# A change to a kernel

A Trainium2 kernel in raw Bass. Each change is traced through the code before it is run; then its result is given, and at the end why.

## The inputs

From the reference program:

~~~python
D_MODEL = 1024
BATCH = 1
SEQ = 1024
DEPTH = 1
HEAD_DIM = 64
N_HEADS_A = 8
N_HEADS_B = 8
N_HEADS = N_HEADS_A + N_HEADS_B
D_MIX = N_HEADS * HEAD_DIM
D_A = N_HEADS_A * HEAD_DIM
D_B = N_HEADS_B * HEAD_DIM
KV_RANK_A = 128
N_KV_A = 2
R_A = N_HEADS_A // N_KV_A
N_IDX_HEADS = 8
IDX_DIM = 64
TOPK_A = 256
N_KV_B = 2
R_B = N_HEADS_B // N_KV_B
D_KV_B = N_KV_B * HEAD_DIM
CMP_BLOCK = 32
CMP_STRIDE = 16
SLC_BLOCK = 64
N_SLC = 16
WINDOW = 512
N_BUCKETS = 32
MAX_DISTANCE = 1024
Q_BLOCK_A = 128
Q_BLOCK_B = 64
EPS = 1e-6
NEG_INF = -1e30
FORCE_BONUS = 1e4
ATTN_SCALE = HEAD_DIM ** -0.5
IDX_SCALE = IDX_DIM ** -0.5
IDX_W_SCALE = N_IDX_HEADS ** -0.5
PROJ_SIZES = (
    D_A, KV_RANK_A, N_IDX_HEADS * IDX_DIM, IDX_DIM, N_IDX_HEADS, D_A,
    D_B, D_KV_B, D_KV_B, D_KV_B, D_KV_B, D_KV_B, D_KV_B, N_HEADS_B * 3, D_B,
)
D_IN = sum(PROJ_SIZES)
PROJ_SPLITS = tuple(int(v) for v in np.cumsum(PROJ_SIZES)[:-1])
kernel_name = 'hybrid_dsa_nsa_parallel_heads'
def setup_inputs(seed: int = 0) -> dict:
    key = jax.random.key(seed)
    ks = jax.random.split(key, 24)
    f32 = jnp.float32
    def nrm(k, shape, scale):
        return jax.random.normal(k, shape, f32) * scale
    def gain(k, shape):
        return 1.0 + 0.01 * jax.random.normal(k, shape, f32)
    return {
        'x': nrm(ks[0], (BATCH, SEQ, D_MODEL), 1.0),
        'rel_bias': nrm(ks[1], (N_BUCKETS, N_HEADS), 0.5),
        'norm_g': gain(ks[2], (DEPTH, D_MODEL)),
        'w_in': nrm(ks[3], (DEPTH, D_MODEL, D_IN), D_MODEL ** -0.5),
        'b_gate_b': nrm(ks[4], (DEPTH, N_HEADS_B * 3), 0.1),
        'kv_norm_a': gain(ks[5], (DEPTH, KV_RANK_A)),
        'w_kv_up_a': nrm(ks[6], (DEPTH, KV_RANK_A, 2 * N_KV_A * HEAD_DIM), KV_RANK_A ** -0.5),
        'q_norm_a': gain(ks[7], (DEPTH, HEAD_DIM)),
        'k_norm_a': gain(ks[8], (DEPTH, HEAD_DIM)),
        'q_norm_b': gain(ks[9], (DEPTH, HEAD_DIM)),
        'k_norm_cmp': gain(ks[10], (DEPTH, HEAD_DIM)),
        'k_norm_slc': gain(ks[11], (DEPTH, HEAD_DIM)),
        'k_norm_win': gain(ks[12], (DEPTH, HEAD_DIM)),
        'cmp_pos_k': nrm(ks[13], (DEPTH, CMP_BLOCK, HEAD_DIM), 0.2),
        'cmp_pos_v': nrm(ks[14], (DEPTH, CMP_BLOCK, HEAD_DIM), 0.2),
        'w_cmp_k1': nrm(ks[15], (DEPTH, CMP_BLOCK * HEAD_DIM, HEAD_DIM), (CMP_BLOCK * HEAD_DIM) ** -0.5),
        'w_cmp_k2': nrm(ks[16], (DEPTH, HEAD_DIM, HEAD_DIM), HEAD_DIM ** -0.5),
        'w_cmp_v1': nrm(ks[17], (DEPTH, CMP_BLOCK * HEAD_DIM, HEAD_DIM), (CMP_BLOCK * HEAD_DIM) ** -0.5),
        'w_cmp_v2': nrm(ks[18], (DEPTH, HEAD_DIM, HEAD_DIM), HEAD_DIM ** -0.5),
        'w_out': nrm(ks[19], (DEPTH, D_MIX, D_MODEL), D_MIX ** -0.5),
    }
def setup_inputs(seed=0):
    import zlib
    import numpy as np
    out = dict(_drawn_inputs(seed))
    spreads = {}
    factors = {'norm_g': 8.0,
     'b_gate_b': 8.0,
     'kv_norm_a': 8.0,
     'q_norm_a': 8.0,
     'k_norm_a': 8.0,
     'q_norm_b': 8.0,
     'k_norm_cmp': 28.185,
     'k_norm_slc': 8.0,
     'k_norm_win': 8.0,
     'cmp_pos_k': 8.0,
     'cmp_pos_v': 6.607}
    for name, (base, spread) in spreads.items():
        noise = np.random.default_rng([zlib.crc32(name.encode()), seed]).standard_normal(out[name].shape)
        drawn = base * np.exp(spread * noise) if base else spread * noise
        out[name] = __import__('jax').numpy.asarray(drawn.astype(out[name].dtype))
    for name, factor in factors.items():
        out[name] = (out[name] * factor).astype(out[name].dtype)
    return out
~~~

## The kernel

This version passes the check below. Parts that the changes do not touch are left out, as marked.

~~~python
import math
from contextlib import ExitStack
import numpy as np
# ... lines 4 to 9 stand in the diff
ACT = mybir.ActivationFunctionType
AX = mybir.AxisListType
P = 128
D = 1024
L = 1024
NT = L // P
KT = D // P
HD = 64
NH = 8
NG = 2
# ... lines 20 to 22 left out
N_SEL = NT - T_SEL
WIN = 512
WB = WIN // P
CMP_BLOCK, CMP_STRIDE = 32, 16
N_C = (L - CMP_BLOCK) // CMP_STRIDE + 1
N_BUCKETS, MAX_DISTANCE = 32, 1024
# ... lines 29 to 34 stand in the diff
REP = 32
CM = 2 * 63
CLINE = CMP_STRIDE * CM
CY = N_C + (NT - 1) * (P // CMP_STRIDE)
SEL_W = [P * (i + 1) for i in SEL_TILES]
SEL_OFF = [sum(SEL_W[:n]) for n in range(N_SEL + 1)]
SEL_TOT = SEL_OFF[-1]
# ... lines 42 to 68 left out
def hybrid_layer(nc, x, rel_bias, norm_g, w_in, b_gate_b, kv_norm_a, w_kv_up_a, q_norm_a, k_norm_a, q_norm_b,
                 k_norm_cmp, k_norm_slc, k_norm_win, cmp_pos_k, cmp_pos_v, w_cmp_k1, w_cmp_k2, w_cmp_v1,
                 w_cmp_v2, w_out, c_line, c_cline, c_eye, c_bits, c_bitsi, c_rows, c_seen, out):
    ctx = ExitStack()
    with ctx:
        def sb(name, shape, dt=F32):
            return ctx.enter_context(nc.sbuf_tensor(name, shape, dt))
# ... lines 76 to 95 stand in the diff
        qbT = r_qk[:, 6144:10240].rearrange("p (m t) -> p m t", m=NH // 2)
        ksT = r_qk[:, 10240:12288].rearrange("p (g t) -> p g t", g=NG)
        kwT = r_qk[:, 12288:14336].rearrange("p (g t) -> p g t", g=NG)
# ... lines 99 to 104 stand in the diff
        vw = sb("vw", [P, NT, NG * HD])
        selmask = sb("selmask", [P, SEL_TOT], BF16)
        r_y = sb("r_y", [P, 2 * (LINE + CLINE)])
        oh = r_y[0:N_BUCKETS + 1, 0:LINE + CLINE]
        lines = r_y[0:2 * NH, LINE + CLINE:2 * (LINE + CLINE)]
        score = r_y[:, 0:SEL_TOT]
        tie = r_y[:, SEL_TOT:SEL_TOT + 512].bitcast(BF16)
        unsel = r_y[:, SEL_TOT + 512:SEL_TOT + 1024].bitcast(BF16)
        ties_to = r_y[:, SEL_TOT + 1024:SEL_TOT + 2048]
        mark = [tie, unsel]
        soft = r_y[:, 0:4096].rearrange("p (b c) -> p b c", b=4)
# ... lines 116 to 124 stand in the diff
        bits = sb("bits", [P, N_BITS])
        bitsi = sb("bitsi", [P, N_BITS], I32)
        small = sb("small", [P, 12 * N_SEL])
        rows = small[:, 0 * N_SEL:1 * N_SEL]
        seen = sb("seen", [P, 1])
        rel = sb("rel", [N_BUCKETS + 1, 2 * NH])
        gx = sb("gx", [P, KT])
        gain = sb("gain", [P, 7])
        G_QA, G_KA, G_QB, G_KC, G_KS, G_KW, G_CKV = range(7)
# ... lines 134 to 137 left out
        kc = r_qk[0:N_C, 2752:3008].rearrange("p (g two d) -> p g two d", g=NG, two=2)
# ... lines 139 to 143 left out
        ssq = sb("ssq", [P, 3, NH])
# ... lines 145 to 147 left out
        kcT = sb("kcT", [P, NG, HD])
# ... lines 149 to 157 left out
        need = small[:, 10 * N_SEL:11 * N_SEL]
        thr = small[:, 11 * N_SEL:12 * N_SEL]
        nmax = sb("nmax", [P, 4, NH])
        rsum = sb("rsum", [P, 4, NH])
        rinv = sb("rinv", [P, NH])
        ps = ctx.enter_context(nc.psum_tensor("ps", [P, 8, BANK], F32))
        s_first = sem("s_first")
# ... lines 165 to 170 stand in the diff
        s_gp = sem("s_gp")
        s_sqx = sem("s_sqx")
        s_rx = sem("s_rx")
        s_h = sem("s_h")
        s_ht = sem("s_ht")
        s_hact = sem("s_hact")
        s_hdve = sem("s_hdve")
        s_pr = sem("s_pr")
        s_pre = sem("s_pre")
        s_sc = sem("s_sc")
        s_relu = sem("s_relu")
        s_acc = sem("s_acc")
# ... lines 183 to 190 left out
        s_tre = sem("s_tre")
# ... lines 192 to 213 left out
        s_yt = sem("s_yt")
        s_yta = sem("s_yta")
        s_ytd = sem("s_ytd")
# ... lines 217 to 238 stand in the diff
        units += [("qiT", cb, half) for cb in range(4) for half in range(2)]
# ... lines 240 to 270 stand in the diff
                trs_before_cmp = sum(what == "tr" for what, _ in stage_order)
                stage_order.append(("compress", 0))
                waiting.append((u, tr_no[("kc", 0)]))
            while waiting and waiting[0][0] <= u - LAG:
                stage_order.append(("tr", waiting.pop(0)[1]))
            if units[u][:2] in tr_no:
                waiting.append((u, tr_no[units[u][:2]]))
        stage_order += [("tr", m) for _, m in waiting]
# ... lines 279 to 336 left out
        for half in range(2):
# ... lines 338 to 346 left out
        def _(sp):
            for dst, src in first_loads:
                sp.dma_start(dst, src).then_inc(s_first, 16)
            for t in range(NT):
                sp.dma_start(x_in[:, t, :], x[0, t * P:(t + 1) * P, :]).then_inc(s_x[t], 16)
            def load_chunk(c):
# ... lines 353 to 367 stand in the diff
                        for dst, src in const_loads:
                            sp.dma_start(dst, src).then_inc(s_const, 16)
                if c == 1:
                    sp.wait_ge(s_linesb, N_LINE)
# ... lines 372 to 385 stand in the diff
                        sp.dma_start(strip[b * REP:(b + 1) * REP, :, c0:c1], src)\
                          .then_inc((s_bstrip if h0 else s_astrip)[n], 16)
            sp.wait_ge(s_qk, FIRST_A)
            sp.dma_start(wout[:, :, :], w_out[0].rearrange("(k p) c -> p k c", p=P)).then_inc(s_wo, 16)
            sp.wait_ge(s_lg, FIRST_A)
            sp.dma_start(x_res[:, :, :], x[0].rearrange("(t p) c -> p t c", p=P)).then_inc(s_xr, 16)
            for t in range(NT):
                sp.wait_ge(s_oadd, t + 1)
                sp.dma_start(out[0, t * P:(t + 1) * P, :], x_res[:, t, :]).then_inc(s_out, 16)
            sp.wait_ge(s_out, 16 * NT)
        @block.gpsimd
        def _(pool):
# ... lines 398 to 408 left out
            for n, col in enumerate((G_QA, G_QB)):
                nc.gpsimd.tensor_scalar(gain[:, col:col + 1], gain[:, col:col + 1], HD ** -0.5, None,
                                        ALU.mult).then_inc(s_ncst, 1)
                pool.wait_ge(s_ncst, n + 2)
            for n in range(2):
                pool.wait_ge(s_sqx, 4 * (n + 1))
                part = ssx[:, 4 * n:4 * n + 4]
                link(nc.gpsimd.tensor_scalar(part, part, 1.0 / D, EPS, ALU.mult, ALU.add))
                nc.gpsimd.tensor_tensor(part, part, minus_half[:, 0:4], ALU.pow).then_inc(s_rx, 1)
            def norm(n):
                kind, t = norms[n]
                if kind == "kc":
                    pool.wait_ge(s_cme, 4)
                else:
                    pool.wait_ge(s_pre, unit_no[("small" if kind == "ckv" else kind, t, 0)] + 1)
                if kind == "ckv":
# ... lines 425 to 436 stand in the diff
                if kind == "ckv":
                    nc.gpsimd.tensor_tensor(cols, cols, ss.to_broadcast([P, P]), ALU.mult).then_inc(s_nrm, 1)
                elif kind == "kc":
                    for two in range(2):
                        r = ss.unsqueeze(2).to_broadcast([N_C, NG, HD])
                        done = nc.gpsimd.tensor_tensor(kc[:, :, two, :], kc[:, :, two, :], r, ALU.mult)
                        if two == 0:
# ... lines 444 to 462 stand in the diff
                for n, i in enumerate(SEL_TILES):
# ... lines 464 to 475 stand in the diff
            nc.gpsimd.memset(winb[:, :], 0.0).then_inc(s_masks, 1)
            pool.wait_ge(s_masks, 2)
            nc.gpsimd.affine_select(out=eyeb[:, :], in_=eyeb[:, :], compare_op=ALU.not_equal, fill=1.0, base=0,
# ... lines 479 to 483 left out
        def _(act):
            sqo = [0]
            def squares(src, ss, w):
                if sqo[0] >= 2:
                    act.wait_ge(s_sqo, sqo[0] - 1)
                nc.scalar.activation(junk[0:src.shape[0], sqo[0] % 2, 0:w], src, ACT.Square,
                                     accum_out=ss).then_inc(s_sqo, 1)
                sqo[0] += 1
            for t in range(NT):
                act.wait_ge(s_x[t], 16)
                if t >= 2:
                    act.wait_ge(s_sqx, t - 1)
                nc.scalar.activation(square[t % 2], x_in[:, t, :], ACT.Square,
# ... lines 497 to 510 stand in the diff
            def unit(u):
                kind, a, half = units[u]
# ... lines 513 to 523 stand in the diff
                    squares(bank[:, 0:P], ssq[:, n % 3, 0:1], P)
# ... lines 525 to 561 stand in the diff
                bank = ps[:, 4 + m % 4, :]
                if kind == "ckvT":
                    nc.scalar.activation(ckvT[:, t * BANK:(t + 1) * BANK], bank, ACT.Copy,
                                         scale=gain[:, G_CKV:G_CKV + 1]).then_inc(s_tre, 1)
# ... lines 566 to 584 stand in the diff
                act.wait_ge(s_cme, 1)
                for v in range(2):
                    nc.scalar.activation(hid[:, v * NG:(v + 1) * NG, 0:N_C],
                                         ps[0:HD, 6:8, v * HD:v * HD + N_C],
                                         ACT.Gelu_apprx_tanh, bias=hid_c[:, v:v + 1]).then_inc(s_cme, 1)
                act.wait_ge(s_cmp, 2)
                n = norm_no[("kc", 0)]
                free_nat(n)
                src = ps[0:N_C, 6, :]
# ... lines 594 to 598 left out
                for two in range(2):
                    r = slice(two * HD, two * HD + N_C)
                    last = nc.scalar.activation(vc[r, :, two, :], ps[r, 6, P:2 * P].rearrange("p (g d) -> p g d", g=NG),
                                                ACT.Copy)
                last.then_inc(s_cme, 1)
            def score_relu(n):
                i, h = sjobs[n]
                act.wait_ge(s_sc, n + 1)
                if n >= 2:
                    act.wait_ge(s_acc, n - 1)
                w = P * (i + 1)
                nc.scalar.activation(relu[:, n % 2, 0:w],
                                     ps[:, 4 + 2 * (n % 2):6 + 2 * (n % 2), :].rearrange("p b c -> p (b c)")[:, 0:w],
                                     ACT.Relu, scale=HD ** -0.5).then_inc(s_relu, 1)
            for step in stage_order:
                what, n = step
                if what == "unit":
                    unit(n)
                elif what == "tr":
                    tr_out(n)
                elif what == "score":
# ... lines 620 to 625 stand in the diff
                if what == "qk":
                    br, i, h = jobs[n]
                    act.wait_ge(s_lg, n + 1)
                    s = set_no[set_of(jobs[n])]
                    if br == "c":
                        v = soft[:, n % 4, 0:BANK].rearrange("p (h c) -> p h c", h=NH)[:, :, 0:N_C]
# ... lines 632 to 644 left out
            for t in range(NT):
# ... lines 646 to 648 left out
                nc.scalar.activation(yT[:, t % 2, 0:4, :], ps[:, 4 + 2 * (t % 2), :].rearrange("p (k t) -> p k t", k=4),
                                     ACT.Copy).then_inc(s_yta, 1)
        @block.vector
        def _(dve):
# ... lines 653 to 657 left out
            for n, (m, at, cn) in enumerate(line_parts):
                dve.wait_ge(s_line, n + 1)
                nc.vector.tensor_copy(lines[0:m, at:at + cn], ps[0:m, n, 0:cn]).then_inc(s_linesb, 1)
# ... lines 661 to 671 stand in the diff
            dve.wait_ge(s_lined, 32)
            for n, (i, h) in enumerate(sjobs):
                o = SEL_OFF[i - T_SEL]
                w = P * (i + 1)
                y = score[:, o:o + w]
                dve.wait_ge(s_relu, n + 1)
                if h == 0:
                    nc.vector.tensor_scalar(y, relu[:, n % 2, 0:w], widx[:, i, h:h + 1], None, ALU.mult).then_inc(s_acc, 1)
                else:
                    dve.wait_ge(s_acc, n)
                    nc.vector.scalar_tensor_tensor(out=y, in0=relu[:, n % 2, 0:w], scalar=widx[:, i, h:h + 1], in1=y,
                                                   op0=ALU.mult, op1=ALU.add).then_inc(s_acc, 1)
            dve.wait_ge(s_acc, len(sjobs))
# ... lines 685 to 704 left out
            for n in range(N_SEL):
                y = score[:, SEL_OFF[n]:SEL_OFF[n + 1]]
                last = nc.vector.tensor_scalar(y, y, sgn[:, n:n + 1], None, ALU.mult)
# ... lines 708 to 760 left out
            def finish(s, k):
                br, i, g = sets[s]
                heads = slice(0, NH) if br == "c" else slice(g * HG, (g + 1) * HG)
                cols = slice(heads.start * HD, heads.stop * HD)
# ... lines 765 to 770 left out
                dst = o_acc[:, cols] if br == "c" else head_o[:, cols]
                if br == "c":
                    o_ps = ps[:, 6 + s % 2, :].rearrange("p (h d) -> p h d", h=NH)
                else:
                    o_ps = ps[:, 6 + s % 2, :].rearrange("p (h g d) -> p h g d", h=HG, g=NG)[:, :, g, :]
                dve.wait_ge(s_pv, k + 1)
                nc.vector.tensor_tensor(dst.rearrange("p (h d) -> p h d", h=nh), o_ps,
                                        r.unsqueeze(2).to_broadcast([P, nh, HD]), ALU.mult).then_inc(s_oe, 1)
# ... lines 779 to 784 stand in the diff
                    link(nc.vector.tensor_tensor(zy, zy, o_acc[:, cols], ALU.mult))
                if br == "a":
                    y_done[0] += 1
                    nc.vector.tensor_tensor(zy, zy, dst, ALU.mult).then_inc(s_y, 1)
# ... lines 789 to 791 left out
            for what, n in events:
                if what == "qk":
                    br, i, h = jobs[n]
# ... lines 795 to 806 left out
                    if br == "c":
                        c0 = (P // CMP_STRIDE) * (NT - 1 - i)
# ... lines 809 to 856 left out
        def _(pe):
            mm = nc.tensor.matmul
            pe.wait_ge(s_first, 16 * N_FIRST)
            pe.wait_ge(s_ncst, 1)
            for n, (m, at, cn) in enumerate(line_parts):
                lhs = rel[:, :] if m == 2 * NH else rel[:, NH:2 * NH]
                mm(ps[0:m, n, 0:cn], lhs, oh[:, at:at + cn], start=True, stop=True).then_inc(s_line, 1)
            pe.wait_ge(s_linesb, N_LINE)
            for c in range(2 * KT):
                half, k = divmod(c, KT)
# ... lines 867 to 879 stand in the diff
                    pe.wait_ge(s_pre, u - 3)
                if kind == "up":
                    if a == 0:
# ... lines 883 to 905 stand in the diff
                w = P * (i + 1)
                for b in range(0, w, BANK):
                    cn = min(BANK, w - b)
                    last = mm(ps[:, 4 + 2 * (n % 2) + b // BANK, 0:cn], qiT[r, h // 2, i * P:(i + 1) * P], kiT[r, b:b + cn],
                              start=True, stop=True)
                last.then_inc(s_sc, 1)
            def tr(m):
                kind, t = trs[m]
                if m >= 4:
                    pe.wait_ge(s_tre, m - 3)
                if m == 0:
                    pe.wait_ge(s_relu, len(sjobs))
                if m == trs_before_cmp:
                    pe.wait_ge(s_cme, 4)
                if kind == "ckvT":
                    pe.wait_ge(s_nrm, 4 * (t + 1))
                    for n in range(4):
                        last = nc.tensor.transpose(ps[:, 4 + m % 4, n * P:(n + 1) * P], ckv[:, 4 * t + n, :], eye[:, :])
                else:
                    n = norm_no[(kind, t)]
                    pe.wait_ge(s_nrm, n + 1)
                    if kind == "kc":
                        for g in range(NG):
# ... lines 929 to 935 stand in the diff
            def compress():
                pe.wait_ge(s_w[CH_W1 % 2], chunk_arrived(CH_W1))
                pe.wait_ge(s_pre, unit_no[("kcT", 1, 1)] + 1)
                pe.wait_ge(s_tre, trs_before_cmp)
                for v in range(2):
                    for j in range(CMP_BLOCK):
                        mm(ps[0:HD, 6, 256 + v:257 + v], w1[0:HD, v, j, :], posT[0:HD, v, j:j + 1], start=(j == 0),
                           stop=(j == CMP_BLOCK - 1))
                    for g in range(NG):
                        r = slice(g * HD, (g + 1) * HD)
                        for j in range(CMP_BLOCK):
                            last = mm(ps[0:HD, 6 + g, v * HD:v * HD + N_C], w1[r, v, j, :],
# ... lines 948 to 951 left out
                for v in range(2):
                    for g in range(NG):
                        for at in (0, HD)[0:1 + v]:
                            last = mm(ps[at:at + N_C, 6, (v * NG + g) * HD:(v * NG + g + 1) * HD],
# ... lines 956 to 969 left out
            for what, n in events:
                if what == "qk":
                    br, i, h = jobs[n]
# ... lines 973 to 1064 left out
~~~

## The check

Each version is built for the chip and then run in the instruction-level simulator with its race detector on. The run must end, and the outputs must be finite and agree with the reference within bounds. A version can fail by a data race, a semaphore race, a deadlock, NaN or inf, wrong values, a read of memory that it has not written, or a refusal by the build. The simulator fills memory that was never written with NaN and refuses most reads of bytes that still belong to an earlier tile. The race detector takes semaphore waits and drains, with what follows from them, as order. Queue order serves between TensorE's matmuls and transposes, except in the row-tile case below; on another engine it does not order a compute instruction's write after an earlier compute instruction's read, whatever the distance. It also counts as data races, when nothing orders them, two engines on one PSUM bank and 32-partition quadrant, reads included; two matmuls from different row tiles of one tiling mode into one bank and quadrant; and two Pool instructions in which different Q7 cores both read or both write the same 16 partitions, the cores being counted from each operand's start partition. A wait on an engine's compute instruction covers its earlier compute instructions. Most reads of SBUF or PSUM bytes last written under another tensor's name are refused, padding included.

## Change 1, to the kernel above

~~~diff
--- before.py
+++ after.py
@@ -4,6 +4,7 @@
 import concourse.bass as bass
 from concourse import mybir
 F32 = mybir.dt.float32
+F32R = mybir.dt.float32r
 BF16 = mybir.dt.bfloat16
 I32 = mybir.dt.int32
 ALU = mybir.AluOpType
@@ -29,6 +30,7 @@
 EPS = 1e-6
 NEG = -1e30
 BANK = 512
+CW = 256
 C_QA, C_CKV, C_QI, C_KI, C_WI, C_ZA = 0, 512, 640, 1152, 1216, 1224
 C_QB, C_KC, C_KS, C_GB, C_ZB, C_END = 1736, 2248, 2504, 3016, 3040, 3552
 LINE = L + P - 1
@@ -76,20 +78,24 @@
         def sem(name):
             return ctx.enter_context(nc.semaphore(name))
         line_dram = nc.dram_tensor("line_dram", (2 * NH, REP, LINE), F32, kind="Internal").ap()
+        z_dram = nc.dram_tensor("z_dram", (NT, P, D), F32, kind="Internal").ap()
         cline_dram = nc.dram_tensor("cline_dram", (NH, CLINE), F32, kind="Internal").ap()
-        r_big = sb("r_big", [P, 16384])
-        hT = r_big[:, 0:8192].rearrange("p (k t) -> p k t", k=KT)
-        wbuf = r_big[:, 8192:16384].rearrange("p (b k c) -> p b k c", b=2, k=KT)
-        strip_a = r_big[:, 0:8192].rearrange("p (h x) -> p h x", h=NH)
-        strip_b = r_big[:, 8192:16384].rearrange("p (h x) -> p h x", h=NH)
+        def overlay(n, *names):
+            views = []
+            for name in names[:-1]:
+                with nc.sbuf_tensor(name, [P, n], F32) as view:
+                    views.append(view)
+            return views + [sb(names[-1], [P, n])]
+        o_ht, o_strip_a = overlay(8192, "ht_hi", "strip_a")
+        hT_hi = o_ht[:, :].rearrange("p (k t) -> p k t", k=KT)
+        strip_a = o_strip_a[:, :].rearrange("p (h x) -> p h x", h=NH)
+        o_raw, o_parts, o_strip_b = overlay(8192, "w_raw", "w_parts", "strip_b")
+        wraw, wbuf = (o[:, :].rearrange("p (b part k c) -> p b part k c", b=2, part=2, k=KT) for o in (o_raw, o_parts))
+        strip_b = o_strip_b[:, :].rearrange("p (h x) -> p h x", h=NH)
         x_res = strip_b
-        r_z = sb("r_z", [P, 8192])
-        x_in = r_z[:, :].rearrange("p (t c) -> p t c", t=NT)
-        z = x_in
-        qiT = r_z[:, 0:4096].rearrange("p (m t) -> p m t", m=NH // 2)
-        kiT = r_z[:, 4096:5120]
-        relu = r_z[:, 5120:7168].rearrange("p (b c) -> p b c", b=2)
-        kcT_raw = r_z[:, 5120:7168].rearrange("p (b t) -> p b t", b=2)
+        o_x, o_lo, o_z = overlay(8192, "x_in", "ht_lo", "z")
+        x_in, z = (o[:, :].rearrange("p (t c) -> p t c", t=NT) for o in (o_x, o_z))
+        hT_lo = o_lo[:, :].rearrange("p (t k c) -> p t k c", t=NT, k=KT)
         r_qk = sb("r_qk", [P, 14336])
         qaT = r_qk[:, 0:4096].rearrange("p (m t) -> p m t", m=NH // 2)
         kaT = r_qk[:, 4096:6144].rearrange("p (g t) -> p g t", g=NG)
@@ -99,6 +105,10 @@
         wout = r_qk[:, 6144:14336].rearrange("p (k c) -> p k c", k=KT)
         ckv = r_qk[:, 0:1024].rearrange("p (t c) -> p t c", t=NT)
         ckvT = r_qk[:, 1024:2048]
+        kcT_raw = r_qk[:, 3072:5120].rearrange("p (b t) -> p b t", b=2)
+        kiT = r_qk[:, 4096:5120]
+        qiT = r_qk[:, 6144:10240].rearrange("p (m t) -> p m t", m=NH // 2)
+        relu = r_qk[:, 10240:12288].rearrange("p (b c) -> p b c", b=2)
         square = [r_qk[:, 6144 + 1024 * n:7168 + 1024 * n] for n in range(2)]
         va = sb("va", [P, NT, NG * HD])
         vs = sb("vs", [P, NT, NG * HD])
@@ -116,9 +126,11 @@
         probT = r_y[:, 4096:5632].rearrange("p (b c) -> p b c", b=3)
         head_o = r_y[:, 5632:6144]
         yT = r_y[:, 0:2048].rearrange("p (b k t) -> p b k t", b=2, k=KT)
-        nat = sb("nat", [P, 3, BANK])
-        strip_c = nat[:, 0:2, :].rearrange("p b c -> p (b c)")[:, 0:NH * CY].rearrange("p (h y) -> p h y", h=NH)
-        o_acc = nat[:, 2, :]
+        r_nat = sb("r_nat", [P, 3 * BANK])
+        nat = r_nat[:, 0:3 * CW].rearrange("p (b c) -> p b c", b=3)
+        z_out = r_nat[:, 2 * BANK:3 * BANK].rearrange("p (b c) -> p b c", b=2)
+        strip_c = r_nat[:, 0:NH * CY].rearrange("p (h y) -> p h y", h=NH)
+        o_acc = r_nat[:, 2 * BANK:3 * BANK]
         eye = sb("eye", [P, P])
         eyeb = r_y[:, 6144:6208].bitcast(BF16)
         winb = r_y[:, 6208:6272].bitcast(BF16)
@@ -165,6 +177,11 @@
         s_const = sem("s_const")
         s_x = [sem(f"s_x{t}") for t in range(NT)]
         s_w = [sem(f"s_w{b}") for b in range(2)]
+        s_whi = sem("s_whi")
+        s_wlo = sem("s_wlo")
+        s_kdup = sem("s_kdup")
+        s_zout = sem("s_zout")
+        s_zin = [sem(f"s_zin{t}") for t in range(NT)]
         s_line = sem("s_line")
         s_linesb = sem("s_linesb")
         s_lined = sem("s_lined")
@@ -217,22 +234,25 @@
         s_op = sem("s_op")
         s_oadd = sem("s_oadd")
         s_out = sem("s_out")
-        CH_IDX, CH_SMALL, CH_KV, CH_KC, CH_W1, CH_QB, CH_QA, CH_ZA, CH_ZB = range(9)
+        (CH_QI0, CH_QI1, CH_SMALL, CH_KS, CH_KW, CH_KC, CH_W1, CH_QB0, CH_QB1, CH_QA0, CH_QA1, CH_Z0, CH_Z1, CH_Z2,
+         CH_Z3) = range(15)
+        N_CHUNKS = 15
         w_src = w_in[0].rearrange("(k p) c -> p k c", p=P)
         w1_src = [w.rearrange("a (j d) c -> d (a j) c", d=HD) for w in (w_cmp_k1, w_cmp_v1)]
-        w1 = wbuf[:, CH_W1 % 2, :, :].rearrange("p k (f c) -> p (k f) c", f=4).rearrange(
-            "p j c -> p (j c)").rearrange("p (v j c) -> p v j c", v=2, j=CMP_BLOCK)
-        chunk_loads = {
-            CH_IDX: [(0, C_QI, 512)],
-            CH_SMALL: [(0, C_KI, 64), (64, C_KI, 64), (128, C_CKV, 128), (256, C_WI, 8), (264, C_GB, 24)],
-            CH_KV: [(0, C_KS, 512)],
-            CH_KC: [(0, C_KC, 256)],
-            CH_QB: [(0, C_QB, 512)],
-            CH_QA: [(0, C_QA, 512)],
-            CH_ZA: [(0, C_ZA, 512)],
-            CH_ZB: [(0, C_ZB, 512)],
-        }
+        w1 = wraw[:, CH_W1 % 2, :, :, :].rearrange("p part k c -> p (part k c)").rearrange(
+            "p (v j c) -> p v j c", v=2, j=CMP_BLOCK)
+        KI_AT, SMALL_AT, SMALL_W = 0, HD, P + NH + 3 * NH
+        first_col = {CH_QI0: C_QI, CH_QI1: C_QI + CW, CH_KS: C_KS, CH_KW: C_KS + CW, CH_KC: C_KC, CH_QB0: C_QB,
+                     CH_QB1: C_QB + CW, CH_QA0: C_QA, CH_QA1: C_QA + CW, CH_Z0: C_ZA, CH_Z1: C_ZA + CW, CH_Z2: C_ZB,
+                     CH_Z3: C_ZB + CW}
+        chunk_loads = {c: [(0, col, CW)] for c, col in first_col.items()}
+        chunk_loads[CH_SMALL] = [(KI_AT, C_KI, HD), (SMALL_AT, C_CKV, P), (SMALL_AT + P, C_WI, NH),
+                                 (SMALL_AT + P + NH, C_GB, 3 * NH)]
+        chunk_width = {c: CW for c in first_col} | {CH_SMALL: HD + SMALL_W}
         chunk_count = {c: len(v) for c, v in chunk_loads.items()} | {CH_W1: 4}
+        split_chunks = [c for c in range(N_CHUNKS) if c != CH_W1]
+        split_no = {c: n for n, c in enumerate(split_chunks)}
+        SPLIT_LAG = 3
         def chunk_arrived(c):
             return 16 * sum(chunk_count[n] for n in range(c % 2, c + 1, 2))
         units = []
@@ -240,31 +260,45 @@
         units += [("kiT", 0, half) for half in range(2)]
         units += [("small", t, 0) for t in range(NT)]
         N_EARLY = len(units)
-        units += [("kv", t, 0) for t in range(NT)]
+        units += [("ks", t, 0) for t in range(NT)]
+        units += [("kw", t, 0) for t in range(NT)]
         units += [("kcT", cb, half) for cb in range(2) for half in range(2)]
         units += [("up", t, 0) for t in range(NT)]
-        units += [("qb", t, 0) for t in range(NT)]
-        units += [("qa", t, 0) for t in range(NT)]
-        units += [("za", t, 0) for t in range(NT)]
-        units += [("zb", t, 0) for t in range(NT)]
+        for kind in ("qb0", "qb1", "qa0", "qa1", "z0", "z1", "z2", "z3"):
+            units += [(kind, t, 0) for t in range(NT)]
         unit_no = {u: n for n, u in enumerate(units)}
-        CHUNK_OF = {"qiT": CH_IDX, "kiT": CH_SMALL, "small": CH_SMALL, "kv": CH_KV, "kcT": CH_KC, "qb": CH_QB,
-                    "qa": CH_QA, "za": CH_ZA, "zb": CH_ZB}
-        norms = [("ckv", t) for t in range(NT)] + [("kv", t) for t in range(NT)] + [("kc", 0)]
-        norms += [(kind, t) for kind in ("up", "qb", "qa") for t in range(NT)]
+        CHUNK_OF = {"kiT": CH_SMALL, "small": CH_SMALL, "ks": CH_KS, "kw": CH_KW, "kcT": CH_KC, "qb0": CH_QB0,
+                    "qb1": CH_QB1, "qa0": CH_QA0, "qa1": CH_QA1, "z0": CH_Z0, "z1": CH_Z1, "z2": CH_Z2, "z3": CH_Z3}
+        def chunk_of(u):
+            if u[0] == "qiT":
+                return (CH_QI0, CH_QI1)[u[1] // 2]
+            return CHUNK_OF.get(u[0])
+        first_unit, last_unit = {}, {}
+        for n, u in enumerate(units):
+            first_unit.setdefault(chunk_of(u), n)
+            last_unit[chunk_of(u)] = n
+        norms = [(kind, t) for kind in ("ckv", "ks", "kw") for t in range(NT)] + [("kc", 0)]
+        norms += [(kind, t) for kind in ("up", "qb0", "qb1", "qa0", "qa1") for t in range(NT)]
         norm_no = {u: n for n, u in enumerate(norms)}
-        trs = [("ckvT", n) for n in range(2)] + [("kv", t) for t in range(NT)] + [("kc", 0)]
-        trs += [("up", t) for t in range(NT)] + [("qb", t) for t in range(NT)] + [("qa", t) for t in range(NT)]
+        trs = [("ckvT", n) for n in range(2)] + [(kind, t) for kind in ("ks", "kw") for t in range(NT)] + [("kc", 0)]
+        trs += [(kind, t) for kind in ("up", "qb0", "qb1", "qa0", "qa1") for t in range(NT)]
         tr_no = {u: n for n, u in enumerate(trs)}
-        def last_unit(c):
-            return max(n for n, u in enumerate(units) if CHUNK_OF.get(u[0]) == c)
         sjobs = [(i, h) for i in SEL_TILES for h in range(NH)]
         LAG = 2
-        stage_order = [("unit", u) for u in range(N_EARLY)] + [("score", n) for n in range(len(sjobs))]
+        split_at = {(first_unit[c - 1] if c - 1 in first_unit else last_unit[c - 2]) + SPLIT_LAG: c
+                    for c in split_chunks[2:]}
+        stage_order = []
+        for u in range(N_EARLY):
+            stage_order.append(("unit", u))
+            if u in split_at:
+                stage_order.append(("split", split_at[u]))
+        stage_order += [("score", n) for n in range(len(sjobs))]
         stage_order += [("tr", 0), ("tr", 1)]
         waiting = []
         for u in range(N_EARLY, len(units)):
             stage_order.append(("unit", u))
+            if u in split_at:
+                stage_order.append(("split", split_at[u]))
             if units[u] == ("kcT", 1, 1):
                 stage_order += [("tr", m) for _, m in waiting]
                 waiting = []
@@ -353,15 +387,21 @@
                 if c - 2 == CH_W1:
                     sp.wait_ge(s_cmp, 1)
                 elif c >= 2:
-                    sp.wait_ge(s_pr, last_unit(c - 2) + 1)
+                    sp.wait_ge(s_pr, last_unit[c - 2] + 1)
                 if c == CH_W1:
                     for v in range(2):
                         for half in range(2):
                             sp.dma_start(w1[half * HD:(half + 1) * HD, v, :, :], w1_src[v]).then_inc(s_w[c % 2], 16)
                 else:
                     for at, col, n in chunk_loads[c]:
-                        sp.dma_start(wbuf[:, c % 2, :, at:at + n], w_src[:, :, col:col + n]).then_inc(s_w[c % 2], 16)
-            for c in range(9):
+                        sp.dma_start(wraw[:, c % 2, 0, :, at:at + n], w_src[:, :, col:col + n]).then_inc(s_w[c % 2], 16)
+            def store_z(q):
+                for t in range(NT):
+                    sp.wait_ge(s_pre, unit_no[(f"z{q}", t, 0)] + 1)
+                    sp.dma_start(z_dram[t, :, q * CW:(q + 1) * CW], z_out[:, t % 2, :]).then_inc(s_zout, 16)
+            for c in range(N_CHUNKS):
+                if c >= CH_Z2:
+                    store_z(c - CH_Z2)
                 load_chunk(c)
                 if c == 0:
                     with nc.allow_non_contiguous_dma(reason="small vectors, once"):
@@ -372,14 +412,23 @@
                     sp.dma_start(line_dram, lines[:, 0:LINE].unsqueeze(1).to_broadcast([2 * NH, REP, LINE]))\
                       .then_inc(s_lined, 16)
                     sp.dma_start(cline_dram, lines[0:NH, LINE:LINE + CLINE]).then_inc(s_lined, 16)
+                if c == CH_SMALL:
+                    sp.wait_ge(s_pre, unit_no[("kiT", 0, 1)] + 1)
+                    sp.dma_start(kiT[HD:P, :], kiT[0:HD, :]).then_inc(s_kdup, 16)
+            for q in (2, 3):
+                store_z(q)
             sp.wait_ge(s_lined, 32)
             sp.wait_ge(s_tre, len(trs))
             for pb in range(P // CMP_STRIDE):
                 src = bass.AP(tensor=cline_dram.tensor, offset=7 - pb, ap=[[CM, CMP_STRIDE], [CLINE, NH], [1, CY]])
                 sp.dma_start(strip_c[pb * CMP_STRIDE:(pb + 1) * CMP_STRIDE, :, :], src).then_inc(s_cstrip, 16)
             sp.wait_ge(s_pr, len(units))
+            sp.wait_ge(s_zout, 16 * 4 * NT)
             for strip, pieces, h0 in ((strip_b, B_PIECES, NH), (strip_a, A_PIECES, 0)):
                 for n, (c0, c1) in enumerate(pieces):
+                    if h0 and n == 1:
+                        for t in range(NT):
+                            sp.dma_start(z[:, t, :], z_dram[t]).then_inc(s_zin[t], 16)
                     for b in range(P // REP):
                         src = bass.AP(tensor=line_dram.tensor, offset=h0 * REP * LINE + P - 1 - REP * b + c0,
                                       ap=[[LINE - 1, REP], [REP * LINE, NH], [1, c1 - c0]])
@@ -425,12 +474,10 @@
                     ss, cols, w = ssq[:, n % 3, 0:1], ckv[:, t, :], P
                 elif kind == "kc":
                     ss, cols, w = ssq[0:N_C, n % 3, 0:NG], kc, HD
-                elif kind == "up":
-                    ss, cols, w = ssq[:, n % 3, 0:NG], nat[:, n % 3, 0:2 * P], HD
-                elif kind == "kv":
-                    ss, cols, w = ssq[:, n % 3, 0:2 * NG], nat[:, n % 3, :], HD
+                elif kind in ("ks", "kw", "up"):
+                    ss, cols, w = ssq[:, n % 3, 0:NG], nat[:, n % 3, :], HD
                 else:
-                    ss, cols, w = ssq[:, n % 3, 0:NH], nat[:, n % 3, :], HD
+                    ss, cols, w = ssq[:, n % 3, 0:CW // HD], nat[:, n % 3, :], HD
                 link(nc.gpsimd.tensor_scalar(ss, ss, 1.0 / w, EPS, ALU.mult, ALU.add))
                 mh = minus_half[0:ss.shape[0], 0:ss.shape[1]]
                 link(nc.gpsimd.tensor_tensor(ss, ss, mh, ALU.pow))
@@ -444,19 +491,18 @@
                             link(done)
                         else:
                             done.then_inc(s_nrm, 1)
-                elif kind in ("kv", "up"):
-                    ng = ss.shape[1]
-                    v = cols.rearrange("p (b two d) -> p b two d", b=ng, two=2)
+                elif kind in ("ks", "kw", "up"):
+                    v = cols.rearrange("p (b two d) -> p b two d", b=NG, two=2)
                     for two in range(2):
-                        r = ss.unsqueeze(2).to_broadcast([P, ng, HD])
+                        r = ss.unsqueeze(2).to_broadcast([P, NG, HD])
                         done = nc.gpsimd.tensor_tensor(v[:, :, two, :], v[:, :, two, :], r, ALU.mult)
                         if two == 0:
                             link(done)
                         else:
                             done.then_inc(s_nrm, 1)
                 else:
-                    v = cols.rearrange("p (h d) -> p h d", h=NH)
-                    r = ss.unsqueeze(2).to_broadcast([P, NH, HD])
+                    v = cols.rearrange("p (h d) -> p h d", d=HD)
+                    r = ss.unsqueeze(2).to_broadcast([P, CW // HD, HD])
                     nc.gpsimd.tensor_tensor(v, v, r, ALU.mult).then_inc(s_nrm, 1)
             def mask_diagonals(seen_value):
                 pool.wait_ge(s_flip, seen_value)
@@ -464,12 +510,23 @@
                     d = score[:, SEL_OFF[n] + i * P:SEL_OFF[n] + (i + 1) * P]
                     nc.gpsimd.affine_select(out=d, in_=d, compare_op=ALU.is_ge, fill=NEG, base=0,
                                             pattern=[[-1, P]], channel_multiplier=1).then_inc(s_mask, 1)
-            for t in range(NT):
-                norm(t)
-            mask_diagonals(1)
-            mask_diagonals(2)
-            for n in range(NT, len(norms)):
-                norm(n)
+            def split(c):
+                pool.wait_ge(s_whi, split_no[c] + 1)
+                w = chunk_width[c]
+                raw, lo, hi = wraw[:, c % 2, 0, :, 0:w], wbuf[:, c % 2, 0, :, 0:w], wbuf[:, c % 2, 1, :, 0:w]
+                nc.gpsimd.tensor_tensor(lo.bitcast(F32R), raw, hi, ALU.subtract).then_inc(s_wlo, 1)
+            split(0)
+            split(1)
+            for what, n in stage_order:
+                if what == "split":
+                    split(n)
+                elif what == "unit" and units[n][0] not in ("qiT", "kiT", "kcT", "z0", "z1", "z2", "z3"):
+                    norm(norm_no[("ckv" if units[n][0] == "small" else units[n][0], units[n][1])])
+                elif what == "compress":
+                    norm(norm_no[("kc", 0)])
+                elif what == "tr" and n == 0:
+                    mask_diagonals(1)
+                    mask_diagonals(2)
             pool.wait_ge(s_sel, 1)
             nc.gpsimd.memset(eyeb[:, :], 0.0).then_inc(s_masks, 1)
             pool.wait_ge(s_masks, 1)
@@ -497,14 +554,20 @@
                                      accum_out=ssx[:, t:t + 1]).then_inc(s_sqx, 1)
             act.wait_ge(s_const, 16 * N_CONST)
             act.wait_ge(s_ncst, 3)
-            for c in range(0, 2 * KT, 2):
+            def split(c):
+                act.wait_ge(s_w[c % 2], chunk_arrived(c))
+                w = chunk_width[c]
+                nc.scalar.activation(wbuf[:, c % 2, 1, :, 0:w].bitcast(F32R), wraw[:, c % 2, 0, :, 0:w],
+                                     ACT.Copy).then_inc(s_whi, 1)
+            split(0)
+            for c in range(2 * KT):
                 act.wait_ge(s_ht, c + 1)
                 half, k = divmod(c, KT)
-                nc.scalar.activation(hT[:, k, half * BANK:(half + 1) * BANK], ps[:, c % 8, :], ACT.Copy,
+                nc.scalar.activation(hT_hi[:, k, half * BANK:(half + 1) * BANK].bitcast(F32R), ps[:, c % 8, :], ACT.Copy,
                                      scale=gx[:, k:k + 1]).then_inc(s_hact, 1)
-            nats = [0]
+            split(1)
             def free_nat(n):
-                if n >= 3 and norms[n - 3][0] in ("kv", "up", "qb", "qa"):
+                if n >= 3 and norms[n - 3][0] not in ("ckv", "kc"):
                     act.wait_ge(s_tr, tr_no[norms[n - 3]] + 1)
                 elif n >= 3:
                     act.wait_ge(s_nrm, n - 2)
@@ -513,11 +576,10 @@
                 act.wait_ge(s_pr, u + 1)
                 bank = ps[:, u % 4, :]
                 if kind == "qiT":
-                    if u == 0:
-                        act.wait_ge(s_ht, 2 * KT)
                     nc.scalar.activation(qiT[:, a, half * BANK:(half + 1) * BANK], bank, ACT.Copy).then_inc(s_pre, 1)
                 elif kind == "kiT":
-                    nc.scalar.activation(kiT[:, half * BANK:(half + 1) * BANK], bank, ACT.Copy).then_inc(s_pre, 1)
+                    nc.scalar.activation(kiT[0:HD, half * BANK:(half + 1) * BANK], bank[0:HD, :],
+                                         ACT.Copy).then_inc(s_pre, 1)
                 elif kind == "small":
                     n = norm_no[("ckv", a)]
                     free_nat(n)
@@ -525,37 +587,29 @@
                     nc.scalar.activation(ckv[:, a, :], bank[:, 0:P], ACT.Copy)
                     nc.scalar.activation(widx[:, a, :], bank[:, P:P + NH], ACT.Copy, scale=NH ** -0.5)
                     nc.scalar.activation(gates[:, a, :], bank[:, P + NH:P + NH + 3 * NH], ACT.Copy).then_inc(s_pre, 1)
-                elif kind in ("kv", "up"):
+                elif kind in ("ks", "kw", "up"):
                     n = norm_no[(kind, a)]
                     free_nat(n)
-                    if kind == "kv":
-                        kcols, vcols = (0, 2 * P), ((vs, P), (vw, 3 * P))
-                    else:
-                        kcols, vcols = (0,), ((va, P),)
-                    for b, c0 in enumerate(kcols):
-                        for g in range(NG):
-                            squares(bank[:, c0 + g * HD:c0 + (g + 1) * HD], ssq[:, n % 3, b * NG + g:b * NG + g + 1], HD)
-                    for b, c0 in enumerate(kcols):
-                        dst = nat[:, n % 3, b * 2 * P:(b + 1) * 2 * P].rearrange("p (g two d) -> p g two d", g=NG, two=2)
-                        for two in range(2):
-                            nc.scalar.activation(dst[:, :, two, :],
-                                                 bank[:, c0:c0 + P].rearrange("p (g d) -> p g d", g=NG), ACT.Copy)
-                    for dst, c0 in vcols:
-                        last = nc.scalar.activation(dst[:, a, :], bank[:, c0:c0 + P], ACT.Copy)
-                    last.then_inc(s_pre, 1)
+                    for g in range(NG):
+                        squares(bank[:, g * HD:(g + 1) * HD], ssq[:, n % 3, g:g + 1], HD)
+                    dst = nat[:, n % 3, :].rearrange("p (g two d) -> p g two d", g=NG, two=2)
+                    for two in range(2):
+                        nc.scalar.activation(dst[:, :, two, :], bank[:, 0:P].rearrange("p (g d) -> p g d", g=NG), ACT.Copy)
+                    nc.scalar.activation({"ks": vs, "kw": vw, "up": va}[kind][:, a, :], bank[:, P:2 * P],
+                                         ACT.Copy).then_inc(s_pre, 1)
                 elif kind == "kcT":
-                    if a == 0 and half == 0:
-                        act.wait_ge(s_acc, len(sjobs))
                     nc.scalar.activation(kcT_raw[:, a, half * BANK:(half + 1) * BANK], bank, ACT.Copy).then_inc(s_pre, 1)
-                elif kind in ("qb", "qa"):
+                elif kind[0] == "q":
                     n = norm_no[(kind, a)]
                     free_nat(n)
-                    for h in range(NH):
+                    for h in range(CW // HD):
                         squares(bank[:, h * HD:(h + 1) * HD], ssq[:, n % 3, h:h + 1], HD)
-                    nc.scalar.activation(nat[:, n % 3, :], bank, ACT.Copy).then_inc(s_pre, 1)
+                    nc.scalar.activation(nat[:, n % 3, :], bank[:, 0:CW], ACT.Copy).then_inc(s_pre, 1)
                 else:
-                    c0 = 0 if kind == "za" else BANK
-                    nc.scalar.activation(z[:, a, c0:c0 + BANK], bank, ACT.Silu).then_inc(s_pre, 1)
+                    stores = int(kind[1]) * NT + a
+                    if stores >= 2:
+                        act.wait_ge(s_zout, 16 * (stores - 1))
+                    nc.scalar.activation(z_out[:, a % 2, :], bank[:, 0:CW], ACT.Silu).then_inc(s_pre, 1)
             def tr_out(m):
                 kind, t = trs[m]
                 act.wait_ge(s_tr, m + 1)
@@ -566,19 +620,18 @@
                     return
                 b4 = bank.rearrange("p (m t) -> p m t", m=4)
                 cols = slice(t * P, (t + 1) * P)
-                if kind == "kv":
-                    nc.scalar.activation(ksT[:, :, cols], b4[:, 0:2, :], ACT.Copy, scale=gain[:, G_KS:G_KS + 1])
-                    nc.scalar.activation(kwT[:, :, cols], b4[:, 2:4, :], ACT.Copy,
-                                         scale=gain[:, G_KW:G_KW + 1]).then_inc(s_tre, 1)
-                elif kind == "up":
-                    nc.scalar.activation(kaT[:, :, cols], b4[:, 0:2, :], ACT.Copy,
-                                         scale=gain[:, G_KA:G_KA + 1]).then_inc(s_tre, 1)
-                elif kind == "kc":
-                    nc.scalar.activation(kcT[:, :, 0:N_C], b4[:, 0:2, 0:N_C], ACT.Copy,
-                                         scale=gain[:, G_KC:G_KC + 1]).then_inc(s_tre, 1)
+                if m == 2:
+                    act.wait_ge(s_acc, len(sjobs))
+                if kind == "kc":
+                    dst, src, g = kcT[:, :, 0:N_C], b4[:, 0:2, 0:N_C], G_KC
+                elif kind in ("ks", "kw", "up"):
+                    keys, g = {"ks": (ksT, G_KS), "kw": (kwT, G_KW), "up": (kaT, G_KA)}[kind]
+                    dst, src = keys[:, :, cols], b4[:, 0:2, :]
                 else:
-                    dst, g = (qbT, G_QB) if kind == "qb" else (qaT, G_QA)
-                    nc.scalar.activation(dst[:, :, cols], b4[:, :, :], ACT.Copy, scale=gain[:, g:g + 1]).then_inc(s_tre, 1)
+                    queries, g = (qbT, G_QB) if kind[1] == "b" else (qaT, G_QA)
+                    pair = 2 * int(kind[2])
+                    dst, src = queries[:, pair:pair + 2, cols], b4[:, 0:2, :]
+                nc.scalar.activation(dst, src, ACT.Copy, scale=gain[0:dst.shape[0], g:g + 1]).then_inc(s_tre, 1)
             def compress_steps():
                 act.wait_ge(s_cmp, 1)
                 nc.scalar.activation(hid_c[:, :], ps[0:HD, 6, 256:258], ACT.Copy).then_inc(s_cme, 1)
@@ -620,6 +673,8 @@
                     score_relu(n)
                 elif what == "compress":
                     compress_steps()
+                elif what == "split":
+                    split(n)
             act.wait_ge(s_gate, 1)
             nc.scalar.activation(gates[:, :, :], gates[:, :, :], ACT.Sigmoid).then_inc(s_gate, 1)
             for what, n in events:
@@ -661,11 +716,14 @@
             for t in range(NT):
                 dve.wait_ge(s_rx, t // 4 + 1)
                 nc.vector.tensor_scalar(x_in[:, t, :], x_in[:, t, :], ssx[:, t:t + 1], None, ALU.mult).then_inc(s_h, 1)
-            for c in range(1, 2 * KT, 2):
-                dve.wait_ge(s_ht, c + 1)
+            for c in range(2 * KT):
+                dve.wait_ge(s_hact, c + 1)
                 half, k = divmod(c, KT)
-                nc.vector.tensor_scalar(hT[:, k, half * BANK:(half + 1) * BANK], ps[:, c % 8, :], gx[:, k:k + 1], None,
-                                        ALU.mult).then_inc(s_hdve, 1)
+                nc.vector.scalar_tensor_tensor(
+                    out=hT_lo[:, 4 * half:4 * half + 4, k, :].bitcast(F32R),
+                    in0=ps[:, c % 8, :].rearrange("p (t c) -> p t c", t=4), scalar=gx[:, k:k + 1],
+                    in1=hT_hi[:, k, half * BANK:(half + 1) * BANK].rearrange("p (t c) -> p t c", t=4),
+                    op0=ALU.mult, op1=ALU.subtract).then_inc(s_hdve, 1)
             dve.wait_ge(s_pre, N_EARLY)
             nc.vector.tensor_tensor(gates[:, :, :], gates[:, :, :],
                                     bgate[:, :].unsqueeze(1).to_broadcast([P, NT, 3 * NH]), ALU.add).then_inc(s_gate, 1)
@@ -779,6 +837,8 @@
                 dve.wait_ge(s_oe, s + 1)
                 c0 = cols.start + (0 if br == "a" else BANK)
                 zy = z[:, i, c0:c0 + nh * HD]
+                if br == "w" and g == 0:
+                    dve.wait_ge(s_zin[i], 16)
                 if br in "sw":
                     link(nc.vector.tensor_tensor(o_acc[:, cols], o_acc[:, cols], dst, ALU.add))
                 if br == "w":
@@ -867,13 +927,12 @@
                 if k == 0:
                     pe.wait_ge(s_h, 4 * (half + 1))
                 if c >= 8:
-                    pe.wait_ge(*((s_hact, (c - 8) // 2 + 1) if c % 2 == 0 else (s_hdve, (c - 8) // 2 + 1)))
+                    pe.wait_ge(s_hdve, c - 7)
                 for t in range(4):
                     last = nc.tensor.transpose(ps[:, c % 8, t * P:(t + 1) * P],
                                                x_in[:, half * 4 + t, k * P:(k + 1) * P], eye[:, :])
                 last.then_inc(s_ht, 1)
-            pe.wait_ge(s_hact, KT)
-            pe.wait_ge(s_hdve, KT)
+            pe.wait_ge(s_hdve, 2 * KT)
             def unit(u):
                 kind, a, half = units[u]
                 if u >= 4:
@@ -883,23 +942,30 @@
                         pe.wait_ge(s_tre, 2)
                     mm(ps[:, u % 4, 0:2 * P], ckvT[:, a * P:(a + 1) * P], wup[:, :], start=True, stop=True).then_inc(s_pr, 1)
                     return
-                ch = CHUNK_OF[kind]
-                if unit_no.get((kind, a, half)) == min(n for n, v in enumerate(units) if CHUNK_OF.get(v[0]) == ch):
-                    pe.wait_ge(s_w[ch % 2], chunk_arrived(ch))
-                w = wbuf[:, ch % 2, :, :]
-                for k in range(KT):
-                    if kind in ("qiT", "kiT", "kcT"):
-                        last = mm(ps[:, u % 4, :], w[:, k, a * P:(a + 1) * P], hT[:, k, half * BANK:(half + 1) * BANK],
-                                  start=(k == 0), stop=(k == KT - 1))
-                    else:
-                        c0, cn = (P, P + NH + 3 * NH) if kind == "small" else (0, BANK)
-                        last = mm(ps[:, u % 4, 0:cn], hT[:, k, a * P:(a + 1) * P], w[:, k, c0:c0 + cn],
-                                  start=(k == 0), stop=(k == KT - 1))
+                ch = chunk_of(units[u])
+                if u == first_unit[ch]:
+                    pe.wait_ge(s_wlo, split_no[ch] + 1)
+                for n, (wp, hp) in enumerate(((1, 1), (0, 1), (1, 0))):
+                    for k in range(KT):
+                        begin, end = n == 0 and k == 0, n == 2 and k == KT - 1
+                        if kind in ("qiT", "kiT", "kcT"):
+                            w = wbuf[:, ch % 2, wp, k, (a % 2) * P:(a % 2 + 1) * P]
+                            if hp:
+                                h = hT_hi[:, k, half * BANK:(half + 1) * BANK]
+                            else:
+                                h = hT_lo[:, 4 * half:4 * half + 4, k, :]
+                            last = mm(ps[:, u % 4, :], w.bitcast(F32R), h.bitcast(F32R), start=begin, stop=end)
+                        else:
+                            c0, cn = (SMALL_AT, SMALL_W) if kind == "small" else (0, CW)
+                            h = hT_hi[:, k, a * P:(a + 1) * P] if hp else hT_lo[:, a, k, :]
+                            w = wbuf[:, ch % 2, wp, k, c0:c0 + cn]
+                            last = mm(ps[:, u % 4, 0:cn], h.bitcast(F32R), w.bitcast(F32R), start=begin, stop=end)
                 last.then_inc(s_pr, 1)
             def score_dots(n):
                 i, h = sjobs[n]
                 if n == 0:
                     pe.wait_ge(s_pre, unit_no[("small", 0, 0)])
+                    pe.wait_ge(s_kdup, 16)
                 if n >= 2:
                     pe.wait_ge(s_relu, n - 1)
                 r = slice(HD * (h % 2), HD * (h % 2) + HD)
@@ -929,7 +995,7 @@
                             last = nc.tensor.transpose(ps[:, 4 + m % 4, g * P:g * P + N_C],
                                                        kc[:, g, :, :].rearrange("p a d -> p (a d)"), eye[0:N_C, 0:N_C])
                     else:
-                        for b in range(2 if kind == "up" else 4):
+                        for b in range(2):
                             last = nc.tensor.transpose(ps[:, 4 + m % 4, b * P:(b + 1) * P], nat[:, n % 3, b * P:(b + 1) * P],
                                                        eye[:, :])
                 last.then_inc(s_tr, 1)
~~~

### Trace

1. The diff, hunk by hunk.
- `F32R` and `CW = 256` are added.
- `r_big` and `r_z` become three overlays: `ht_hi`/`strip_a`, `w_raw`/`w_parts`/`strip_b` and `x_in`/`ht_lo`/`z`. `z_dram` is new.
- `kcT_raw`, `kiT`, `qiT` and `relu` move into `r_qk`.
- `nat` becomes 3×256 in `r_nat`. `z_out` is 2×256 at columns 1024:1536, the columns of `o_acc`.
- `s_whi`, `s_wlo`, `s_kdup`, `s_zout` and `s_zin[t]` are new.
- There are 15 weight chunks, with new units, norms, transposes and `split` steps.
- SP gains `store_z`, the `kiT` duplicate and the reload of `z`.
- Pool follows `stage_order` and writes the low weight parts. ACT writes the high parts and all of `hT_hi`. DVE writes `hT_lo`.
- PE runs three fp32r products per unit, with new waits.

2. `hT_lo` lies on `x_in`. Does DVE overwrite x before PE transposes it? Trip c reads `x_in[:, half*4+t, k*P:(k+1)*P]`, and DVE writes `hT_lo[:, 4*half:4*half+4, k, :]`. Both are offsets t*1024 + k*128, the same block. DVE waits on `s_hact` c+1, and ACT waited on `s_ht` c+1. For c=0, c=7 and c=15 only the block already transposed is replaced. Bank c%8 is read by ACT, then by DVE; PE reuses it at c=8 after `s_hdve` 1 and at c=15 after 8. One PSUM operand (`in0`) with an SBUF `in1` is legal for VectorE. Closed by `dve.wait_ge(s_hact, c + 1)`.

3. Weights: raw is `wraw[b,0]`, hi is `wbuf[b,1]`, lo is `wbuf[b,0]` over raw. ACT reads raw after `s_w`, Pool subtracts in place after `s_whi`, and PE waits on `s_wlo`. The reuse load waits on `s_pr` at `last_unit[c-2] + 1`. Each element is read and written at one address. The small chunk is 64+128+8+24 = 224 wide; `kiT` reads columns 0:128 and small reads 64:224, all written. W1 takes 2*32*64 = 4096 columns, one whole buffer, under `w_raw`. Names agree.

4. Can the split order deadlock? Units: qiT 0–7, kiT 8–9, small 10–17, ks 18–25, kw 26–33, kcT 34–37, up 38–45, qb0 46, qb1 54, qa0 62, qa1 70, z0 78, z1 86, z2 94, z3 102. Split 2 stands after unit 7 and its load needs `s_pr` 4. Split 3 stands after unit 11; SP first waits for `s_pre` of unit 9. Split 7 uses `last_unit[5]`+3 = 40, and its load needs 38. Split 8 stands after 49, its load after `s_cmp` 1 from the compress step that follows unit 37. Splits 13 and 14 stand after 89 and 97. `store_z(0)` precedes load 13, and `store_z(1)` precedes load 14. Unit 88 needs nine stores, the ninth being z1's first, issued after load 13 without a cycle. No deadlock is found.

5. The moves into `r_qk`. `kcT_raw[1]` is `kiT`: ACT writes it after `score_relu` has waited for every `s_sc`, so PE has read `kiT`. `relu` is `ksT`: the new `act.wait_ge(s_acc, len(sjobs))` at m == 2 replaces the removed wait. `qiT` is `qbT`, written long after the scores. `kiT[HD:P]` comes from the SP copy, and PE waits on `s_kdup` 16 before the first score.

6. `z_out` has two slots. ACT's unit has `act.wait_ge(s_zout, 16 * (stores - 1))` and then writes `z_out[:, a % 2, :]`; SP waits for each unit's `s_pre` and issues a store with `.then_inc(s_zout, 16)`.
- stores=0 and 1: no wait.
- stores=2: ACT waits for 16, meant as store 0 having finished reading slot 0. ACT has already issued unit 1, so its `s_pre` can have let SP issue store 1. SP does not wait on `s_zout` between stores.
- Stores 0 and 1 are then both in flight on one semaphore. A value of 16 can come from store 1, or from parts of each.
- stores=10: the wait is for 144, nine stores; stores 8 and 9 may both be outstanding.
- stores=31: the wait is for 480, thirty stores; stores 29 and 30 may both be outstanding.

7. Does SP's queue order close this? The Trainium skill's DMA page says that completion is not FIFO per issuing engine, and that two DMAs in flight on one semaphore let a wait pass before the earlier has landed; it asks for one semaphore per in-flight slot. Does another wait close it? `free_nat` does not run in z units, and the ACT wait on `s_pr` concerns PE. PE's `pe.wait_ge(s_pre, u - 3)` says nothing about DMA. Nothing orders store n−1's increment after ACT's wait for store n−2. The suspicion stands: the wait can be met by different increments, and the slot can be overwritten while store n−2 reads it.

8. Are the other DMA counts similar? `s_w[b]` is per buffer, and chunk c+2 is issued only after chunk c's units, hence after the wait for c. `s_x` and `s_zin` have one semaphore per tile. `sp.wait_ge(s_zout, 16 * 4 * NT)` waits for the full 512, which no subset of 32 stores can reach. Only ACT's intermediate counts on `s_zout` are exposed.

9. `o_acc` shares columns 1024:1536 with `z_out`. The compressed branch's `finish` writes `o_acc`; `strip_c` is issued before SP waits for all of `s_zout`. Whether an earlier wait on strip b orders the first such write lies in left-out lines, so this stays a possible second data race.

10. The reload of `z`: SP issues it after `s_zout` 512 and `s_pr` of all units, so `hT_lo` is no longer read. DVE waits on `s_zin[i]` in branch w before using `z[:, i]`.

11. fp32r operands: hi and lo are both written through `.bitcast(F32R)`, and dropping lo×lo is a small loss. The moving operand `hT_lo[:, 4*half:4*half+4, k, :]` has 4×128 elements for a 512-column output; counts agree. The Trainium skill does not say whether the builder wants equal ranks.

12. The finding ranked first is the shared `s_zout`: its wait can be met by either of two outstanding stores, from the third z unit onward. It depends on detection, not on an actual bad interleaving, since the ordering is simply absent. The data race on `z_out` follows from the same place, and the `o_acc` overlap is a lesser doubt. The forecast is a semaphore race.

Verdict before the run: it fails with a semaphore race (chance of passing: 14 in 100).

### Result

The version failed with a semaphore race.

~~~text
SemaphoreRace: Activation (I-1799) waits for semaphore $115 s_zout >= 16, which can be met by SP (I-126) (incremented it to 16) and also by SP (I-128) (incremented it to 32): on hardware the wait may pass after either.
~~~

## Trying a fix

Steps 6 and 7 found this. Activation's I-1799 is the wait for 16 at `stores` 2; SP's I-126 and I-128 are stores 0 and 1. A repair must count each `z_out` slot separately. Step 9's doubt needs all stores finished before `strip_c` loads.

~~~diff
--- before.py
+++ after.py
@@ -181,5 +181,5 @@
         s_wlo = sem("s_wlo")
         s_kdup = sem("s_kdup")
-        s_zout = sem("s_zout")
+        s_zout = [sem(f"s_zout{b}") for b in range(2)]
         s_zin = [sem(f"s_zin{t}") for t in range(NT)]
         s_line = sem("s_line")
@@ -399,5 +399,5 @@
                 for t in range(NT):
                     sp.wait_ge(s_pre, unit_no[(f"z{q}", t, 0)] + 1)
-                    sp.dma_start(z_dram[t, :, q * CW:(q + 1) * CW], z_out[:, t % 2, :]).then_inc(s_zout, 16)
+                    sp.dma_start(z_dram[t, :, q * CW:(q + 1) * CW], z_out[:, t % 2, :]).then_inc(s_zout[t % 2], 16)
             for c in range(N_CHUNKS):
                 if c >= CH_Z2:
@@ -420,9 +420,10 @@
             sp.wait_ge(s_lined, 32)
             sp.wait_ge(s_tre, len(trs))
+            for b in range(2):
+                sp.wait_ge(s_zout[b], 16 * 2 * NT)
             for pb in range(P // CMP_STRIDE):
                 src = bass.AP(tensor=cline_dram.tensor, offset=7 - pb, ap=[[CM, CMP_STRIDE], [CLINE, NH], [1, CY]])
                 sp.dma_start(strip_c[pb * CMP_STRIDE:(pb + 1) * CMP_STRIDE, :, :], src).then_inc(s_cstrip, 16)
             sp.wait_ge(s_pr, len(units))
-            sp.wait_ge(s_zout, 16 * 4 * NT)
             for strip, pieces, h0 in ((strip_b, B_PIECES, NH), (strip_a, A_PIECES, 0)):
                 for n, (c0, c1) in enumerate(pieces):
@@ -609,5 +610,5 @@
                     stores = int(kind[1]) * NT + a
                     if stores >= 2:
-                        act.wait_ge(s_zout, 16 * (stores - 1))
+                        act.wait_ge(s_zout[a % 2], 16 * (stores // 2))
                     nc.scalar.activation(z_out[:, a % 2, :], bank[:, 0:CW], ACT.Silu).then_inc(s_pre, 1)
             def tr_out(m):
~~~

Before write k, ACT waits for k//2 stores of its slot; that slot's next store follows the write through `s_pre`, so no uncounted increment can meet the wait. Each slot has 16 stores, giving a final count of 256. The earlier SP wait also puts the stores before any use of `strip_c`, hence likely before `o_acc` is written. One more semaphore is small against the 256 on the core, of which some are reserved. The main risk is another fault hidden in the large change. Chance of passing: 77 in 100.

The patched version passed the check.

The run confirms that the detector finds no fault in the patched version, which was not run on a chip. The per-slot counts cure the fault. "A repair must count each `z_out` slot separately" is too strong: SP could wait for each store before issuing the next. That step 9's doubt "needs all stores finished" before the `strip_c` loads is a guess at left-out lines; the moved wait gives up overlap between those loads and the last stores.

## Why change 1 failed

A DMA's completion is not FIFO per issuing engine, and with two in flight on one semaphore a partial count does not name the one that landed: the Trainium skill's DMA page gives the rule. A chip could be harmed too: Silu may overwrite a slot still being read (not run). The kernel before the change wrote Silu straight into `z` and had no such stores to wait for.

The trace in hindsight. Steps 6 and 7 decided it: the wait for 16 at `stores` = 2, and the refusal to take SP's issue order as completion order. The recounts of units 78 to 109 for z, 144 at `stores` = 10, 480 at 31 and 512 in all hold. Step 9 rested on left-out lines; the patched version waits for all stores before the `strip_c` loads, so its pass does not show whether the earlier order was enough. Step 11's doubt about the moving operand's shape is settled for the build, since the patched version keeps that matmul. Step 1's "three fp32r products per unit" is false for the `up` units, which still run one plain matmul each; the result does not turn on it.

To carry over. When a change adds DMAs over several slots, check whether another slot's DMA can be in flight at the wait for one slot; if both increment one semaphore and nothing orders one's increment after the other's or after the wait, an intermediate count does not say which DMA finished.
